# A change to a kernel

A Trainium2 kernel in Tile for eight cores. Each change is traced through the code before it is run; then its result is given, and at the end why.

## The inputs

From the reference program:

~~~python
D_MODEL = 1024
BATCH = 1
SEQ = 1024
DEPTH = 2
N_HEADS = 16
N_KV_HEADS = 4
HEAD_DIM = 64
GROUP = N_HEADS // N_KV_HEADS
ATTN_WIDTH = N_HEADS * HEAD_DIM
KV_WIDTH = N_KV_HEADS * HEAD_DIM
WINDOW = 128
BLOCK = 128
ATTN_IN = 2 * ATTN_WIDTH + 2 * KV_WIDTH
POOL_WIDTH = D_MODEL
POOL_WINDOWS = (2, 4, 8, 16)
N_POOL_GROUPS = len(POOL_WINDOWS)
POOL_GC = POOL_WIDTH // N_POOL_GROUPS
POOL_IN = 2 * POOL_WIDTH
N_MIXERS = 2
N_A = (DEPTH + 1) // 2
N_B = DEPTH // 2
EPS = 1e-6
DEPTH_2 = 1
GRID_W = 64
N_META = 16
NA_HEADS = 8
NA_HEAD_DIM = 64
NA_WIDTH = NA_HEADS * NA_HEAD_DIM
NA_WIN_H = 8
NA_WIN_W = 16
HG_HEADS = 4
HG_DK = 128
HG_DV = 128
HG_KDIM = HG_HEADS * HG_DK
HG_VDIM = HG_HEADS * HG_DV
HG_CHUNK = 16
D_FF = 4 * D_MODEL
IN_SPLIT = (NA_WIDTH, NA_WIDTH, NA_WIDTH,
            HG_KDIM, HG_KDIM, HG_KDIM, HG_VDIM, HG_VDIM,
            D_MODEL, D_MODEL)
IN_COLS = sum(IN_SPLIT)
_drawn_inputs = setup_float32
def setup_float32(seed=0):
    out = dict(first_inputs(seed))
    for name, value in second_inputs(seed + 1).items():
        if name != "x":
            out[name + "_2"] = value
    return out
def setup_float32(seed=0):
    import zlib
    import numpy as np
    out = dict(_drawn_inputs(seed))
    spreads = {}
    factors = {'attn_sinks': 8.0, 'hg_norm_2': 3.246, 'na_rpb_2': 8.0, 'hg_lb_logits_2': 3.477}
    for name, (base, spread) in spreads.items():
        noise = np.random.default_rng([zlib.crc32(name.encode()), seed]).standard_normal(out[name].shape)
        drawn = base * np.exp(spread * noise) if base else spread * noise
        out[name] = __import__('jax').numpy.asarray(drawn.astype(out[name].dtype))
    for name, factor in factors.items():
        out[name] = (out[name] * factor).astype(out[name].dtype)
    return out
def setup_inputs():
    return {k: jnp.asarray(v).astype(jnp.bfloat16) for k, v in setup_float32(0).items()}
~~~

## The kernel

This version passes the check below. Parts that the changes do not touch are left out, as marked.

~~~python
import ml_dtypes
import numpy as np
import concourse.bass as bass
import concourse.tile as tile
from concourse import mybir
from concourse.kernels.custom_comms.mesh import (
    tile_mesh_allgather_device,
    tile_mesh_alltoall_device,
)
from concourse.kernels.custom_comms.operand import get_peer_info
from concourse.libnrt import (
    TRN2_NUM_CORES_PER_NODE,
    PhysicalAddress,
    logical_to_physical_core_id,
)
BF = mybir.dt.bfloat16
F32 = mybir.dt.float32
U16 = mybir.dt.uint16
ACT = mybir.ActivationFunctionType
ALU = mybir.AluOpType
AX = mybir.AxisListType
G = [list(range(8))]
EPS = 1e-6
NEG = -1e30
NRING = 10
T2 = 17
T4 = 9
LEVELS = (1, 2, 4, 8, 16, 32, 64)
def input_shard_spec():
    return {}
def _consts():
# ... lines 32 to 45 left out
    for r in range(8):
        for gi, w in enumerate((2, 4, 8, 16)):
            for t in range(128):
                cnt = min(r * 128 + t + 1, w)
                for s in range(t - w + 1, t + 1):
                    if s >= 0:
                        bands[r, s, gi, t] += 1.0 / cnt
                    elif r > 0:
                        halo[r, 16 * (r - 1) + 16 + s, gi, t] += 1.0 / cnt
                bands[r, t, gi, t] -= 1.0
    c["bands"] = bands.astype(b)
    c["halo"] = halo.astype(b)
# ... lines 58 to 75 left out
        same = (i // (2 * h)) == (j // (2 * h))
# ... lines 77 to 89 left out
def kernel(tc, ins, outs):
    nc = tc.nc
    v, s, pe, gp, sy = nc.vector, nc.scalar, nc.tensor, nc.gpsimd, nc.sync
    C = {k: nc.inline_tensor(a, name="cst_" + k) for k, a in _consts().items()}
# ... lines 94 to 96 left out
    with contextlib.ExitStack() as ctx:
        P = lambda name, bufs: ctx.enter_context(tc.sbuf_pool(name=name, bufs=bufs))
# ... lines 99 to 102 left out
        psum = ctx.enter_context(tc.psum_pool(name="psum", bufs=6))
        psumt = ctx.enter_context(tc.psum_pool(name="psumt", bufs=2))
        dpool = ctx.enter_context(tc.tile_pool(name="dram", bufs=1, space=bass.MemoryType.DRAM))
        ctx.enter_context(nc.allow_non_contiguous_dma(reason="per-core columns and small tables"))
        ctx.enter_context(tc.manual_schedule())
        def mm_bank():
            return psum.tile([128, 512], F32, name="mm", tag="mm")
        def tr_bank():
            return psumt.tile([128, 1024], BF, name="tr", tag="tr")
        def t2(name, shape=(128, 8, 128), dt=BF):
            return ap.tile(list(shape), dt, name=name, tag="t2", bufs=T2)
        def t4(name, shape=(128, 1024), dt=F32):
            return ap.tile(list(shape), dt, name=name, tag="t4", bufs=T4)
        def wtile():
            return wp.tile([128, 8, 512], BF, name="w", tag="w")
        def kpn(src, p=128):
            return src.rearrange("(k p) n -> p k n", p=p)
        def wload(src, c0, n=512):
            t = wtile()
            sy.dma_start(out=t[:, :, :n], in_=kpn(src[:, c0 : c0 + n]))
            return t
        X = ins["x"][0]
# ... lines 125 to 127 left out
        mhalf = cp.tile([128, 4], F32, name="mhalf")
        gp.memset(mhalf[:], -0.5)
        warm = cp.tile([128, 4], F32, name="warm")
        s.activation(warm[:], mhalf[:], ACT.Tanh)
        ident = cp.tile([128, 128], BF, name="ident")
        s.dma_start(out=ident[:], in_=C["ident"][:])
        zt = ap.tile([23, 64], BF, name="zt")
        gp.memset(zt[:], 0.0)
        s.dma_start(out=zt[4:19, 17:48], in_=ins["na_rpb_2"][0, bass.ds(pid, 1)].rearrange("o a b -> (o a) b"))
        rows = cp.tile([44, 128], BF, name="rows")
        s.dma_start(out=rows[0:16], in_=ins["norm_g"][:].rearrange("i (k p) -> (i k) p", p=128))
        swa = cp.tile([128, 512], BF, name="swa")
# ... lines 140 to 143 left out
        ipar = cp.tile([128, 128], BF, name="ipar")
        s.dma_start(out=ipar[:], in_=C["ipar"][bass.ds(pid, 1)].rearrange("o p n -> (o p) n"))
        parity = cp.tile([128, 2], F32, name="parity")
        s.dma_start(out=parity[:], in_=C["par"][bass.ds(pid, 1)].rearrange("o p n -> (o p) n"))
        CT = dpool.tile([3, 16, 23, 32], BF, name="CT")
        def row_load(i, vec):
            n = 4 if i == 5 else 8
            sy.dma_start(out=rows[8 * i : 8 * i + n], in_=vec.rearrange("(k p) -> k p", p=128))
        W1 = ins["attn_w_in"][0]
        W2 = ins["pool_w_in"][0]
        WI = ins["w_in_2"][0]
        w_q = [wload(W1, 0)]
        w_kv = wload(W1, 1024)
        sink = cp.tile([128, 16], BF, name="sink")
# ... lines 158 to 165 left out
        bands = cp.tile([128, 4, 128], BF, name="bands")
        sy.dma_start(out=bands[:], in_=C["bands"][bass.ds(pid, 1)].rearrange("o p g n -> (o p) g n"))
        halo = cp.tile([128, 4, 16], BF, name="halo")
# ... lines 169 to 172 left out
        lbl = ap.tile([128, 2], BF, name="lbl")
# ... lines 174 to 181 left out
        fg = cp.tile([128, 1024], BF, name="fg")
        sy.dma_start(out=fg[:], in_=ins["final_g"][:].partition_broadcast(128))
        w_o2 = [wload(ins["pool_w_out"][0], 0), wload(ins["pool_w_out"][0], 512)]
        nab = cp.tile([128, 6, 384], BF, name="nab")
        def bias_rows(hh):
            for rl in range(8):
                d0 = 4 + rl - 4 * hh
                gp.dma_start(
                    out=nab[rl * 16 : rl * 16 + 16, hh * 3 : hh * 3 + 3, :].rearrange("p c (a b) -> p c a b", a=12),
                    in_=CT[:, :, d0 : d0 + 12, :].rearrange("c p a b -> p c a b"),
                )
        gT = cp.tile([128, 44], F32, name="gT")
        gcol = {}
        def put_gcol(r0, r1, names):
            tb = tr_bank()
            pe.transpose(tb[:, 0:r1], rows[0:r1], ident[0:r1, 0:r1])
            v.tensor_copy(gT[:, r0:r1], tb[:, r0:r1])
            for i, name in enumerate(names):
                gcol[name] = gT[:, r0 + 8 * i : r0 + 8 * i + (4 if name == "hg" else 8)]
        def sq(parts, n=128, eng="s"):
            ss = sp.tile([128, 2], F32, name="ss", tag="ss", bufs=4)
            for i, a in enumerate(parts):
                junk = sp.tile([128, 1024], BF, name="junk", tag="junk", bufs=1)
                w = a.shape[-1]
                if eng == "s":
                    s.activation(junk[:n, 0:w], a, ACT.Square, scale=1.0 / 32, accum_out=ss[:n, i : i + 1])
                else:
                    v.scalar_tensor_tensor(junk[:n, 0:w], a, 1.0 / 1024, a, ALU.mult, ALU.mult, accum_out=ss[:n, i : i + 1])
            return ss
        def rstd(ss, n=128, parts=2):
            if parts == 1:
                v.tensor_scalar(ss[:n, 0:1], ss[:n, 0:1], EPS, None, ALU.add)
            else:
                v.tensor_scalar(ss[:n, 0:1], ss[:n, 0:1], ss[:n, 1:2], EPS, ALU.add, ALU.add)
            if parts == 3:
                v.tensor_tensor(ss[:n, 0:1], ss[:n, 0:1], ss[:n, 2:3], ALU.add)
            r = sp.tile([128, 1], F32, name="r", tag="r", bufs=4)
            gp.tensor_tensor(r[:n], ss[:n, 0:1], mhalf[:n, 0:1], ALU.pow)
            return r
        halves = [slice(0, 512), slice(512, 1024)]
        def to_T(src, r, gname, out3, n=128, split=True):
            h = scaled(src, r, n, split)
            transposed(h, gname, out3, n)
        def scaled(src, r, n=128, split=True):
            h = sp.tile([128, 1024], BF, name="h", tag="h", bufs=2)
            v.tensor_scalar(h[:n, halves[0]], src[:, halves[0]], r[:n], None, ALU.mult)
            if split:
                s.activation(h[:n, halves[1]], src[:, halves[1]], ACT.Copy, scale=r[:n])
            else:
                v.tensor_scalar(h[:n, halves[1]], src[:, halves[1]], r[:n], None, ALU.mult)
            return h
        def transposed(h, gname, out3, n=128):
            tbs = [tr_bank(), tr_bank()]
            for k in range(8):
                pe.transpose(tbs[k // 4][:, (k % 4) * n : (k % 4) * n + n], h[:n, k * 128 : (k + 1) * 128], ident[:n, :n])
            for i in range(2 if n < 128 else 1):
                v.tensor_tensor(
                    out3[:, 4 * i : 4 * i + 4], tbs[i][:, 0 : 4 * n].rearrange("p (k n) -> p k n", k=4),
                    gcol[gname][:, 4 * i : 4 * i + 4, None].to_broadcast([128, 4, n]), ALU.mult,
                )
            if n == 128:
                for k in range(4):
                    s.activation(out3[:, 4 + k], tbs[1][:, k * n : k * n + n], ACT.Copy, scale=gcol[gname][:, 4 + k : 5 + k])
        def silu2(dst, src, n=512):
            th = sp.tile([128, 512], F32, name="th", tag="th", bufs=2)
            s.activation(th[:, :n], src, ACT.Tanh, scale=0.5)
            v.scalar_tensor_tensor(dst, th[:, :n], 1.0, src, ALU.add, ALU.mult)
        hT = t4("hT", (128, 8, 256), BF)
        def square(src, dst):
            junk = sp.tile([128, 1024], BF, name="junk", tag="junk", bufs=1)
            s.activation(junk[:, 0 : src.shape[-1]], src, ACT.Square, scale=1.0 / 32, accum_out=dst)
        def sq2(x):
            ss = sp.tile([128, 2], F32, name="ss", tag="ss", bufs=4)
            square(x[:, halves[0]], ss[:, 0:1])
            junk2 = sp.tile([128, 512], F32, name="junk2", tag="th", bufs=2)
            v.scalar_tensor_tensor(junk2[:], x[:, halves[1]], 1.0 / 1024, x[:, halves[1]], ALU.mult, ALU.mult, accum_out=ss[:, 1:2])
            return ss
# ... lines 259 to 274 left out
        def proj_T(w, hx):
            b = mm_bank()
            for j in range(4):
                for k in range(8):
                    pe.matmul(b[:, j * 128 : j * 128 + 128], w[:, k, j * 128 : j * 128 + 128], hx[:, k, :], start=k == 0, stop=k == 7)
            return b
        hO = hT[:, :, 128:256]
        def q_evac(c, b):
            s.activation(flat(qT[:, 4 * c : 4 * c + 4, :]), b[:], ACT.Copy, scale=0.125)
        nsink = cp.tile([128, 16], F32, name="nsink")
        v.tensor_scalar(nsink[:], sink[:], -1.0, None, ALU.mult)
        st = {}
        def att_m(u):
            c, two = divmod(u, 2)
            ll = slice(64 * two, 64 * two + 64)
            nm = sp.tile([128, 4], F32, name="nm", tag="nm")
            hs = nsink[:].rearrange("p (c j t) -> p c t j", c=2, t=2)[:, c, two]
            banks = []
            for jp in range(2):
                sb_ = mm_bank()
                pe.matmul(sb_[:], ident[:], swa[:], start=True, stop=False, skip_group_check=True)
                for ji in range(2):
# ... lines 297 to 304 left out
            es = sp.tile([128, 4], F32, name="es", tag="es")
            v.tensor_tensor(es[:], nm[:], hs, ALU.subtract)
            st[u] = banks, nm, es
        def att_e(u):
            banks, nm, es = st[u]
            pr = sp.tile([128, 4, 256], BF, name="pr", tag="pr", bufs=2)
            den = sp.tile([128, 4], F32, name="den", tag="den")
            for i in range(4):
                s.activation(pr[:, i], banks[i // 2][:, (i % 2) * 256 : (i % 2) * 256 + 256], ACT.Exp, bias=nm[:, i : i + 1], accum_out=den[:, i : i + 1])
            s.activation(es[:], es[:], ACT.Exp)
            st[u] = pr, den, es
        def att_n(u):
            pr, den, es = st[u]
            v.tensor_tensor(den[:], den[:], es[:], ALU.add)
            rd = sp.tile([128, 4], F32, name="rd", tag="rd")
            v.reciprocal(rd[:], den[:])
            for j in range(4):
                v.tensor_scalar(pr[:, j], pr[:, j], rd[:, j : j + 1], None, ALU.mult)
        def att_t(u):
            pr = st[u][0]
            tb = tr_bank()
            for j in range(4):
                for b in range(2):
                    pe.transpose(tb[:, (2 * j + b) * 128 : (2 * j + b) * 128 + 128], pr[:, j, b * 128 : b * 128 + 128], ident[:])
            pts = sp.tile([128, 1024], BF, name="pts", tag="pts", bufs=2)
            v.tensor_copy(pts[:], tb[:])
            st[u] = pts
        def att_o(u):
            c, two = divmod(u, 2)
            pts = st[u]
            if two == 0:
                st["ob"] = mm_bank()
            ob = st["ob"]
            for j in range(4):
# ... lines 339 to 345 left out
        def att_y(c):
            v.scalar_tensor_tensor(flat(yT[:, 4 * c : 4 * c + 4, :]), st["ob"][:], 0.5, flat(szT[:, 4 * c : 4 * c + 4, :]), ALU.mult, ALU.mult)
        qb = proj_T(w_q[0], hO)
        kTs = [ap.tile([128, 2, 256], BF, name=f"kT{i}", tag="t2", bufs=T2) for i in range(2)]
        for c in range(2):
            kb = mm_bank()
            for k in range(8):
                pe.matmul(kb[:, 0:256], w_kv[:, k, c * 128 : c * 128 + 128], hT[:, k, :], start=k == 0, stop=k == 7)
# ... lines 354 to 369 left out
        vt = t2("vt", (128, 2, 256))
        vb = mm_bank()
        for b in range(2):
            for k in range(8):
# ... lines 374 to 390 left out
        PC = [(0, slice(0, 512)), (1, slice(512, 768)), (1, slice(768, 1024))]
        def cols_mm(xT, w, ks, banks, i):
            n, cs = PC[i]
            o = slice(cs.start - 512 * n, cs.stop - 512 * n)
            for k in ks:
                pe.matmul(banks[i][:, o], xT[:, k, :], w[n][:, k, o], start=k == 0, stop=k == 7)
            return i, cs, banks[i][:, o]
        def first_half(xT, w):
            banks = [mm_bank() for _ in PC]
            for i in range(3):
                cols_mm(xT, w, range(4), banks, i)
            return banks
        def second_half(xT, w, banks):
            for i in range(3):
                yield cols_mm(xT, w, range(4, 8), banks, i)
        att_t(3)
        x1_banks = [mm_bank() for _ in PC]
        cols_mm(yT, w_o1, range(4), x1_banks, 0)
        att_o(3)
# ... lines 410 to 413 left out
        ss_x1 = sp.tile([128, 4], F32, name="ss_x1", tag="ss1")
# ... lines 415 to 420 left out
        lb = ap.tile([128, 4], F32, name="lb")
# ... lines 422 to 430 left out
        for n in range(2):
            b = mm_bank()
            for k in range(8):
                pe.matmul(b[:], h1T[:, k, :], w_u[n][:, k, :], start=k == 0, stop=k == 7)
            (s.copy, v.tensor_copy)[n](u[:, halves[n]], b[:])
        amT = ap.tile([128, 8, 16], BF, name="amT")
# ... lines 437 to 441 left out
        def after(d, trigger):
            tc.add_manual_dep(
                d.ins, trigger.ins.name,
                mybir.DependencyInfo(mybir.DependencyClass.Sync, mybir.DependencyReason.DATA),
                reason="the gather goes first",
            )
        wtp = ap.tile([128, 8, 768], BF, name="wtp", tag="t12", bufs=1)
# ... lines 449 to 452 left out
        ):
            d = sy.dma_start(out=wtp[:, :, dst : dst + n], in_=kpn(WI[:, bass.ds(pid * 64 + src, n)]))
            after(d, halo_trig)
        sy.dma_start(out=wtp[:, :, 384:512], in_=kpn(WI[:, bass.ds((pid // 2) * 128 + 3072, 128)]))
        for i in range(2):
            sy.dma_start(out=wtp[:, :, 512 + 128 * i : 640 + 128 * i], in_=kpn(WI[:, bass.ds(pid * 128 + 4096 + 1024 * i, 128)]))
        w_g = wload(WI, 3584)
        namt = wtile()
        namv = namt[:].rearrange("p a b -> p (a b)")[:, 0:2304].rearrange("p (c n) -> p c n", c=6)
        sy.dma_start(out=namv, in_=C["nam"][:])
        jrev = cp.tile([128, 128], BF, name="jrev")
        sy.dma_start(out=jrev[:], in_=C["jrev"][:])
        lvl = cp.tile([128, 11, 32], U16, name="lvl")
        sy.dma_start(out=lvl[:], in_=C["lvl"][:])
        nfg = cp.tile([128, 1024], BF, name="nfg")
# ... lines 468 to 471 left out
        for c in range(2):
            spz = t2("spz", (128, 4, 128))
            zb = proj_T(w_pz[c], h1T)
            if c == 0:
                pb, hb = [mm_bank(), mm_bank()], mm_bank()
                pb4 = [t[:].rearrange("p (c n) -> p c n", c=4) for t in pb]
                hb8 = hb[:, 0:128].rearrange("p (c n) -> p c n", c=8)
# ... lines 479 to 482 left out
                hh16 = sp.tile([128, 8, 16], F32, name="hh16", tag="hh16", bufs=1)
# ... lines 484 to 493 left out
        for c in range(2):
            b = mm_bank()
            for j in range(4):
                g, m = (4 * c + j) // 2, (4 * c + j) % 2
                for k in range(2):
                    pe.matmul(b[:, j * 128 : j * 128 + 128], w_mix[:, 2 * g + k, m * 128 : m * 128 + 128], pT[:, 2 * g + k, :], start=k == 0, stop=k == 1)
            v.scalar_tensor_tensor(flat(y2T[:, 4 * c : 4 * c + 4, :]), b[:], 0.5, flat(szs[:, 4 * c : 4 * c + 4, :]), ALU.mult, ALU.mult)
        x2_banks = [mm_bank() for _ in PC]
        x2, y2 = t4("x2"), t4("y2")
        ss1 = sp.tile([128, 4], F32, name="ss1", tag="ss1")
        ss2 = sp.tile([128, 4], F32, name="ss2", tag="ss2")
# ... lines 505 to 515 left out
        ra = sp.tile([128, 1], F32, name="ra", tag="ra")
        gp.tensor_tensor(ra[:], ss2[:, 0:1], mhalf[:, 0:1], ALU.pow)
        rx = sp.tile([128, 1], F32, name="rx", tag="rx")
        gp.tensor_tensor(rx[:], ss1[:, 0:1], mhalf[:, 0:1], ALU.pow)
        aT = t2("aT")
        to_T(y2[:], ra, "nx", aT[:])
        aTp = [t4(f"aT{i}", (128, 8, 2, 128), BF) for i in range(4)]
        with tc.collective(replica_groups=G, shared_outs=[a[:] for a in aTp], sems=4) as cc:
            for i in range(4):
                cc.remote_dma_broadcast_einops(aTp[i][:], aT[:, 2 * i : 2 * i + 2, :], remote_sem=cc.sems[i], repeat="R p k t -> S p R k t")
            trig = cc.last_trigger
            for i in range(4):
                cc.wait_inc(cc.sems[i], 16, acquire=[aTp[i][:]])
        x3 = t4("x3")
        v.tensor_scalar(x3[:], y2[:], rx[:], None, ALU.mult)
# ... lines 531 to 534 left out
        NT = 1040
        u_ = t4("u_", (128, NT))
        nak = t2("nak", (64, NT))
        ivm = ap.tile([16, 128], BF, name="ivm")
        nvm2 = ap.tile([128, 128], BF, name="nvm2")
        gp.memset(nvm2[:], 0.0)
        prs = [ap.tile([128, 512], BF, name=f"prn{i}") for i in range(3)]
        for i in range(3):
            gp.memset(prs[i][:, 400:512], 0.0)
        b = mm_bank()
        for t in range(2):
            for k in range(8):
                pe.matmul(b[:, t * 16 : t * 16 + 16], wtp[:, k, t * 128 : t * 128 + 128], amT[:, k, :], start=k == 0, stop=k == 7)
        v.tensor_copy(nak[:, 0:16], b[hi, 0:16])
        s.activation(u_[:, 0:16], b[:, 16:32], ACT.Tanh, scale=0.5)
        b = mm_bank()
        for k in range(8):
            pe.matmul(b[0:16, 0:192], amT[:, k, :], wtp[:, k, 320:512], start=k == 0, stop=k == 7)
        for t in range(2):
            v.tensor_scalar(nvm2[0:16, 64 * t : 64 * t + 64], b[0:16, 0:64], parity[0:16, t : t + 1], None, ALU.mult)
# ... lines 555 to 557 left out
        def wload2(out, src):
            h = out.shape[1] // 2
            d = sy.dma_start(out=out[:, 0:h], in_=src[:, 0:h])
            sy.dma_start(out=out[:, h:], in_=src[:, h:])
            if not first:
                after(d, trig)
                first.append(d)
        def full(src, c0):
            t = wtile()
            wload2(t[:], kpn(src[:, c0 : c0 + 512]))
            return t
# ... lines 569 to 573 left out
        wload2(w_nav, kpn(ins["w_na_out_2"][0]))
        w_ow = [full(ins["w_o_2"][0], 512 * n) for n in range(2)]
        w_up = [full(ins["w_up_2"][0], 512 * n) for n in range(8)]
        w_dn = []
        for n in range(8):
            t = wtile()
            wload2(rows4(t), kpn(ins["w_down_2"][0][512 * n : 512 * n + 512, :]))
            w_dn.append(t)
        naq, qq, iv = t2("naq", (64, 1024)), t2("qq", (128, 1024)), t2("iv")
        def tp(m0, half):
            b = mm_bank()
            for k in range(8):
                pe.matmul(b[:], wtp[:, k, m0 : m0 + 128], aTp[k // 2][:, 4 * half : 4 * half + 4, k % 2, :], start=k == 0, stop=k == 7)
            return b
        F, Sx, Px = t4("F", (128, NT)), t4("Sx", (128, NT)), t4("Px", (128, NT))
        kk = t2("kk", (128, 1024))
        W0 = (0, 8, 24, 32)
        nvw = [t2(f"nvw{i}", (128, 2, 4, 4, 32)) for i in range(2)]
        lb_, c_, lbc, nc_ = (lb[:, i : i + 1] for i in range(4))
        gp.memset(Sx[hi, 0:16], 0.0)
        gp.memset(Px[lo, 0:16], 0.0)
        bq = [mm_bank(), mm_bank()]
        for kp in range(4):
            for half in range(2):
                for k in (2 * kp, 2 * kp + 1):
                    pe.matmul(bq[half][:], wtp[:, k, 256:384], aTp[kp][:, 4 * half : 4 * half + 4, k % 2, :], start=k == 0, stop=k == 7)
        ths = []
        for half in range(2):
            th = sp.tile([128, 512], F32, name="th", tag="th", bufs=2)
            s.activation(th[lo], bq[half][lo, :], ACT.Tanh, scale=0.5)
            ths.append(th)
        tots = {1: F}
        def tot_of(h):
            n0 = 0 if h <= 8 else 16
            tot = tots[h]
            tv = tot[:, n0 // h :].rearrange("p (b two) -> p b two", two=2) if h > 1 else tot[:].rearrange("p (b two) -> p b two", two=2)
            return tv
        def next_tot(h):
            tv = tot_of(h)
            nb = tv.shape[1]
            nt = ap.tile([128, nb], F32, name=f"tot{h}")
            v.tensor_tensor(nt[:, :, None], tv[:, :, 0:1], tv[:, :, 1:2], ALU.mult)
            tots[2 * h] = nt
        def nv_windows(half):
            b3 = bq[half][hi, :].rearrange("p (a r c) -> p a r c", r=4, c=64)
            for g in range(4):
                s.copy(nvw[half][hi, :, g], b3[:, :, :, W0[g] : W0[g] + 32])
        for half in range(2):
            cs = halves[half]
            v.scalar_tensor_tensor(qq[lo, cs], ths[half][lo], 1.0, bq[half][lo, :], ALU.add, ALU.mult)
            gp.tensor_copy(qq[hi, cs], qq[lo, cs])
        nv_windows(0)
        for half in range(2):
            cs = halves[half]
            c0 = 16 + 512 * half
            zs = slice(0 if half == 0 else c0, c0 + 512)
            ps = slice(c0, c0 + 512)
            bz = tp(128, half)
            s.activation(u_[:, ps], bz[:], ACT.Tanh, scale=0.5)
            v.tensor_scalar(F[:, zs], u_[:, zs], lb[:, 1:2], lb[:, 2:3], ALU.mult, ALU.add)
            gp.tensor_tensor(Px[lo, ps], qq[lo, cs], F[lo, ps], ALU.mult)
            s.activation(Px[hi, zs], u_[hi, zs], ACT.Identity, scale=lb[hi, 3:4], bias=lb[hi, 1:2])
            v.tensor_tensor(Sx[hi, ps], qq[hi, cs], F[hi, ps], ALU.mult)
            v.tensor_scalar(Sx[lo, zs], u_[lo, zs], lb[lo, 3:4], lb[lo, 1:2], ALU.mult, ALU.add)
            if half == 0:
                nv_windows(1)
        next_tot(1)
        q3 = qq[:].rearrange("p (c t) -> p c t", c=8)
        k3 = kk[:].rearrange("p (c t) -> p c t", c=8)
        def kk_copy():
            s.activation(kk[:], u_[:, 16:], ACT.Identity, scale=lb[:, 3:4], bias=lb[:, 1:2])
        def qk(half):
            lev["qk", half] = tp(0, half)
        def qk_out(half):
            cs = halves[half]
            b = lev["qk", half]
            s.activation(
                naq[:, cs].rearrange("p (g r c) -> p r g c", g=4, r=8),
                b[lo, :].rearrange("p (r g c) -> p r g c", g=4, r=8), ACT.Copy, scale=0.125,
            )
            s.copy(nak[:, 16 + 512 * half : 528 + 512 * half], b[hi, :])
        def ivs(half):
            b = lev["iv", half] = mm_bank()
            for j in range(4):
                for k in range(8):
                    pe.matmul(b[:, j * 128 : j * 128 + 128], aTp[k // 2][:, 4 * half + j, k % 2, :], wtp[:, k, 384:512], start=k == 0, stop=k == 7)
        def iv_out(half):
            s.copy(flat(iv[:, 4 * half : 4 * half + 4, :]), lev["iv", half][:])
        At, KsT, Qin = t2("At"), t2("KsT"), t2("Qin")
        Ac = ap.tile([128, 8, 32], BF, name="Ac", tag="t1", bufs=1)
        kmT = ap.tile([64, 16], BF, name="kmT")
        lev = {}
        def level(h, fwd=None, bwd=None):
            n0 = 0 if h <= 8 else 16
            nb = (NT - n0) // (2 * h)
            fl = lambda t: t[:, n0:].rearrange("p (b two h) -> p b two h", two=2, h=h)
            T = t2(f"T{h}", (128, NT))
            if h < 64:
                v.tensor_copy(fl(T)[:, :, 0], fl(Sx)[:, :, 0])
                s.copy(fl(T)[:, :, 1], fl(Px)[:, :, 1])
            tv = tot_of(h)
            e1, e0 = (tv[:, :, t : t + 1].to_broadcast([128, nb, h]) for t in (1, 0))
            if h < 64:
                gp.tensor_tensor(fl(Px)[:, :, 1], fl(Px)[:, :, 1], e0, ALU.mult)
                if fwd:
                    level_out(fwd, (0,))
                v.tensor_tensor(fl(Sx)[:, :, 0], fl(Sx)[:, :, 0], e1, ALU.mult)
            else:
                f3 = lambda t: t.rearrange("p c (two h) -> p c two h", two=2)
                Ko, Qo = f3(KsT[:]), f3(Qin[:])
                gp.tensor_tensor(Qo[lo, :, 1], fl(Px)[lo, :, 1], e0[lo], ALU.mult)
                s.copy(Ko[lo, :, 1], fl(Sx)[lo, :, 1])
                s.copy(Ko[hi, :, 0], fl(Px)[hi, :, 0])
                v.tensor_tensor(Ko[lo, :, 0], fl(Sx)[lo, :, 0], e1[lo], ALU.mult)
                v.tensor_tensor(Ko[hi, :, 1], fl(Px)[hi, :, 1], e0[hi], ALU.mult)
                v.tensor_copy(fl(T)[:, :, 0], fl(Sx)[:, :, 0])
                s.copy(fl(T)[:, :, 1], fl(Px)[:, :, 1])
            if 1 < h < 64:
                next_tot(h)
            if fwd:
                level_out(fwd, (1,))
            if h == 16:
                gp.tensor_copy(kmT[:], Sx[lo, 0:16])
            lev[h] = T
        def q_in():
            fl = lambda t: t[:, 16:].rearrange("p (b two h) -> p b two h", two=2, h=64)
            e1 = tot_of(64)[:, :, 1:2].to_broadcast([128, 8, 64])
            Qo = Qin[:].rearrange("p c (two h) -> p c two h", two=2)
            v.tensor_tensor(Qo[hi, :, 0], fl(Sx)[hi, :, 0], e1[hi], ALU.mult)
            s.copy(Qo[hi, :, 1], fl(Sx)[hi, :, 1])
            s.copy(Qo[lo, :, 0], fl(Px)[lo, :, 0])
        def level_mm(h):
            T3 = lev[h][:, 16:].rearrange("p (c t) -> p c t", c=8)
            bf, bb = mm_bank(), mm_bank()
            w = max(h, 32)
            for c in range(8):
                o = slice(c * w, c * w + w)
                for blk in range(128 // (2 * h) if h >= 32 else 4):
                    if h >= 32:
                        r0, r1 = 2 * h * blk, 2 * h * blk + h
                        pe.matmul(bf[r0 : r0 + h, o], T3[lo, c, r0 : r0 + h], T3[lo, c, r1 : r1 + h], start=True, stop=True)
                        pe.matmul(bb[r1 : r1 + h, o], T3[hi, c, r1 : r1 + h], T3[hi, c, r0 : r0 + h], start=True, stop=True)
                    else:
                        r0 = 32 * blk
                        pe.matmul(bf[r0 : r0 + 32, o], T3[lo, c, r0 : r0 + 32], T3[lo, c, r0 : r0 + 32], start=True, stop=True)
                        pe.matmul(bb[r0 : r0 + 32, o], T3[hi, c, r0 : r0 + 32], T3[hi, c, r0 : r0 + 32], start=True, stop=True)
            lev[h] = (bf, bb, w)
        def level_out(h, ts=(0, 1)):
            w = lev[h][2]
            for t in ts:
                bk = lev[h][t]
                b3 = bk[:, 0 : 8 * w].rearrange("p (c n) -> p c n", c=8)
                if h >= 32:
                    for blk in range(64 // h):
                        r = (2 * h * blk, 2 * h * blk + h)
                        (s.copy if t == 0 else v.tensor_copy)(At[r[t] : r[t] + h, :, r[1 - t] : r[1 - t] + h], b3[r[t] : r[t] + h])
                elif h == 1 and t == 0:
                    v.tensor_copy(Ac[:], b3)
                else:
                    n = 2 * (16, 8, 4, 2, 1).index(h) + t
                    v.copy_predicated(Ac[:], lvl[:, n : n + 1, :].to_broadcast([128, 8, 32]), b3)
        def diag_mm():
            b = mm_bank()
            for c in range(8):
                for blk in range(4):
                    r0 = 32 * blk
                    pe.matmul(b[r0 : r0 + 32, c * 32 : c * 32 + 32], k3[:, c, r0 : r0 + 32], q3[:, c, r0 : r0 + 32], start=True, stop=True)
            lev["d"] = b
        def diag_out():
            v.copy_predicated(Ac[:], lvl[:, 10:11, :].to_broadcast([128, 8, 32]), lev["d"][:, 0:256].rearrange("p (c n) -> p c n", c=8))
        def merge():
            for blk in range(4):
                r = slice(32 * blk, 32 * blk + 32)
                (v.tensor_copy, s.copy)[blk % 2](At[r, :, 32 * blk : 32 * blk + 32], Ac[r])
        vw = [t2(f"vw{i}", (128, 2, 4, 128)) for i in range(2)]
        ona = t2("ona", (128, 8, 128))
        k3n = nak[:, 16:].rearrange("p (r c) -> p r c", c=64)
        ona4 = ona[:].rearrange("p s (r c) -> p (s r) c", c=64)
        na = {}
        def na_v():
            lev["vw"] = [tr_bank(), tr_bank()]
            for rb in range(4):
                for g in range(4):
                    o = ((rb % 2) * 4 + g) * 128
                    for t in (0, 64):
                        pe.transpose(lev["vw"][rb // 2][:, o + t : o + t + 64], nvw[rb // 2][hi, rb % 2, g].rearrange("p r c -> p (r c)"), ipar[hi, t : t + 64])
        def vw_out(i):
            s.copy(vw[i][:].rearrange("p a b n -> p (a b n)"), lev["vw"][i][:])
        def na_s(i):
            hh, g = divmod(i, 4)
            cv = (0, 1, 1, 2)[g]
            b = mm_bank()
            lq = naq[:, i * 128 : i * 128 + 128]
            pe.matmul(b[:, 0:384], jrev[:], nab[:, hh * 3 + 2 - cv, :], start=True, stop=False, skip_group_check=True)
            pe.matmul(b[:, 0:384], lq, k3n[:, 4 * hh : 4 * hh + 12, W0[g] : W0[g] + 32], start=False, stop=True, skip_group_check=True)
            pe.matmul(b[:, 384:400], lq, nak[:, 0:16], start=True, stop=True, skip_group_check=True)
            na[i] = b
        def na_m(i):
            nm = sp.tile([128, 1], F32, name="nm1", tag="nm1")
            v.tensor_reduce(nm[:], na[i][:, 0:400], AX.X, ALU.max, negate=True)
            na[i] = na[i], nm
        def na_e(i):
            b, nm = na[i]
            pr = prs[i % 3]
            den = sp.tile([128, 1], F32, name="den1", tag="den1")
            s.activation(pr[:, 0:400], b[:, 0:400], ACT.Exp, bias=nm[:], accum_out=den[:])
            na[i] = pr, den
        def na_n(i, eng=None):
            pr, den = na[i]
            rd = sp.tile([128, 1], F32, name="rd1", tag="rd1")
            v.reciprocal(rd[:], den[:])
            (eng or v).tensor_scalar(pr[:, 0:400], pr[:, 0:400], rd[:], None, ALU.mult)
        def na_t(i):
            pr = na[i][0]
            tb = tr_bank()
            for j in range(4):
                pe.transpose(tb[:, j * 128 : j * 128 + 128], pr[:, j * 128 : j * 128 + 128], ident[:])
            na[i] = tb
        def na_c(i, cpy=None):
            tb = na[i]
            pt = sp.tile([128, 512], BF, name="ptn", tag="ptn", bufs=3)
            (cpy or s.copy)(pt[:], tb[:, 0:512])
            na[i] = pt, tb
        def na_o(i, cpy=None):
            hh, g = divmod(i, 4)
            pt, tb = na[i]
            ob = tb[:, 512:768].bitcast(F32)
            for j in range(3):
                pe.matmul(ob, vw[(hh + j) // 2][:, (hh + j) % 2, g, :], pt[:, j * 128 : j * 128 + 128], start=j == 0, stop=False, skip_group_check=True)
            pe.matmul(ob, nvm2[:], pt[:, 384:512], start=False, stop=True, skip_group_check=True)
            (cpy or v.tensor_copy)(
                ona4[:, 8 * hh : 8 * hh + 8, 16 * g : 16 * g + 16], ob.rearrange("p (r c) -> p r c", r=8)
            )
        tgl = [t2(f"tgl{i}") for i in range(2)]
        def gate(gi, half):
            lev["g", gi, half] = tp(512 + 128 * gi, half)
        def gate_out(gi, half):
            b = lev["g", gi, half]
            s.activation(tgl[gi][:, 4 * half : 4 * half + 4, :], b[:].rearrange("p (r t) -> p r t", r=4), ACT.Tanh, scale=0.5)
        Kst, Sb, oh = t2("Kst"), t2("Sb"), t2("oh")
        Dc = ap.tile([128, 8], F32, name="Dc")
        km = ap.tile([16, 64], BF, name="km")
        St = t4("St", (128, 8, 128))
        def state_dc():
            tot = tots[128] = ap.tile([128, 8], F32, name="tot128")
            t64 = tot_of(64)
            gp.tensor_tensor(tot[:, :, None], t64[:, :, 0:1], t64[:, :, 1:2], ALU.mult)
            gp.tensor_copy(Dc[lo], tot[lo])
            for j in range(8):
                gp.tensor_copy(Dc[hi, j : j + 1], tot[hi, 7 - j : 8 - j])
            gp.memset(St[hi, 0, :], 0.0)
            gp.memset(Sb[hi, 7, :], 0.0)
        def km_t():
            lev["km"] = tr_bank()
            pe.transpose(lev["km"][0:16, 0:64], kmT[:], ident[lo, 0:64])
        def km_out():
            s.copy(km[:], lev["km"][0:16, 0:64])
        def s0_mm():
            lev["s0"] = lev["km"][:, 512:768].bitcast(F32)
            pe.matmul(lev["s0"][lo], km[:], ivm[:], start=True, stop=True)
        def s0_out():
            s.copy(St[lo, 0, :], lev["s0"][lo])
        def state_t():
            tbs = [tr_bank(), tr_bank()]
            for i, c in enumerate((0, 7, 1, 6, 2, 5, 3, 4)):
                pe.transpose(tbs[i // 4][:, (i % 4) * 128 : (i % 4) * 128 + 128], KsT[:, c, :], ident[:])
            v.tensor_copy(flat(Kst[:, 0:4]), tbs[0][:, 0:512])
            s.copy(flat(Kst[:, 4:8]), tbs[1][:, 0:512])
        def state_u():
            U = [mm_bank(), mm_bank()]
            slot = {0: 0, 7: 1, 1: 2, 6: 3, 2: 4, 5: 5, 3: 6, 4: 7}
            for j in range(7):
                for half, c in ((lo, j), (hi, 7 - j)):
                    pe.matmul(U[j // 4][half, (j % 4) * 128 : (j % 4) * 128 + 128], Kst[:, slot[c], half], iv[:, c, :], start=True, stop=True)
            lev["U"] = U
        def scan(j):
            v.scalar_tensor_tensor(St[:, j + 1, :], St[:, j, :], Dc[:, j : j + 1], lev["U"][j // 4][:, (j % 4) * 128 : (j % 4) * 128 + 128], ALU.mult, ALU.add)
            s.copy(Sb[hi, 6 - j], St[hi, j + 1])
            if j in (2, 4, 6):
                a = {2: 0, 4: 4, 6: 6}[j]
                v.tensor_copy(Sb[lo, a : j + 2], St[lo, a : j + 2])
        def state_out():
            bA, bB = mm_bank(), mm_bank()
            for i, c in enumerate((3, 4, 2, 5, 1, 6, 0, 7)):
                b = (bA, bB)[i // 4]
                o = slice((c - 2) * 128, (c - 1) * 128) if i < 4 else slice((c % 4) * 128 if c < 2 else (c - 4) * 128, ((c % 4) + 1) * 128 if c < 2 else (c - 3) * 128)
                pe.matmul(b[:, o], At[:, c, :], iv[:, c, :], start=True, stop=False)
                pe.matmul(b[:, o], Qin[:, c, :], Sb[:, c, :], start=False, stop=True)
            s.activation(flat(oh[:, 2:6, :]), bA[:], ACT.Copy, scale=0.5)
            v.tensor_scalar(flat(oh[:, 0:2, :]), bB[:, 0:256], 0.5, None, ALU.mult)
            v.tensor_scalar(flat(oh[:, 6:8, :]), bB[:, 256:512], 0.5, None, ALU.mult)
        tg = [t2(f"tg{i}") for i in range(2)]
        onr = t2("onr")
        onp = t2("onp", (128, 4, 128))
        ohr = t2("ohr")
        a2a = lambda o, i_: tile_mesh_alltoall_device(tc, o, i_, "R P S F -> S P R F", replica_groups=G)
        ohr4 = ohr[:].rearrange("p (h two) n -> p h two n", two=2)
        onr4 = onr[:].rearrange("p (h two) n -> p h two n", two=2)
        o4 = t2("o4", (128, 4, 128), F32)
        ssq = sp.tile([128, 4], F32, name="ssq", tag="ssq")
        rq = sp.tile([128, 4], F32, name="rq", tag="rq")
        og, ogT = t2("og", (128, 512)), t2("ogT", (128, 4, 128))
        tbs = t4("tbs", (128, 8, 128))
        w_hgv = rows4(w_hg)
        def hg_sum():
            v.tensor_tensor(o4[:], ohr4[:, :, 0], ohr4[:, :, 1], ALU.add)
            for i in range(4):
                junk = sp.tile([128, 1024], BF, name="junk", tag="junk", bufs=1)
                if i < 2:
                    s.activation(junk[:, 0:128], o4[:, i], ACT.Square, scale=128**-0.5, accum_out=ssq[:, i : i + 1])
                else:
                    v.scalar_tensor_tensor(og[:, i * 128 : i * 128 + 128], o4[:, i], 1.0 / 128, o4[:, i], ALU.mult, ALU.mult, accum_out=ssq[:, i : i + 1])
        def hg_rstd():
            v.tensor_scalar(ssq[:], ssq[:], EPS, None, ALU.add)
            gp.tensor_tensor(rq[:], ssq[:], mhalf[:], ALU.pow)
            for i in range(4):
                if i < 2:
                    v.tensor_scalar(og[:, i * 128 : i * 128 + 128], o4[:, i], rq[:, i : i + 1], None, ALU.mult)
                else:
                    s.activation(og[:, i * 128 : i * 128 + 128], o4[:, i], ACT.Copy, scale=rq[:, i : i + 1])
        def hg_norm():
            tb = tr_bank()
            for i in range(4):
                pe.transpose(tb[:, i * 128 : i * 128 + 128], og[:, i * 128 : i * 128 + 128], ident[:])
            v.tensor_tensor(flat(ogT[:]), tb[:, 0:512], flat(sgh[:]), ALU.mult)
        def hg_proj(n):
            bh = mm_bank()
            for j in range(4):
                o = slice(j * 128, j * 128 + 128)
                for k in range(4):
                    pe.matmul(bh[:, o], w_hgv[:, k, 512 * n + j * 128 : 512 * n + j * 128 + 128], ogT[:, k, :], start=k == 0, stop=k == 3)
            v.scalar_tensor_tensor(tbs[:, 4 * n : 4 * n + 4], tg[1][:, 4 * n : 4 * n + 4, :], 1.0, bh[:].rearrange("p (j t) -> p j t", j=4), ALU.add, ALU.mult)
        vc = v.tensor_copy
        qk(0)
        qk(1)
        level(1)
        qk_out(0)
        level_mm(1)
        ivs(0)
        level(2)
        qk_out(1)
        level_mm(2)
        ivs(1)
        level(4, fwd=1)
        iv_out(0)
        na_v()
        level_mm(4)
        gate(1, 0)
        level(8, fwd=2)
        iv_out(1)
        vw_out(0)
        level_mm(8)
        na_s(0)
        level(16, fwd=4)
        vw_out(1)
        gate_out(1, 0)
        level_mm(16)
        na_s(1)
        level(32, fwd=8)
        kk_copy()
        na_m(0)
        na_e(0)
        level_mm(32)
        gate(1, 1)
        level_out(16)
        km_t()
        km_out()
        s0_mm()
        level(64)
        s0_out()
        na_m(1)
        na_e(1)
        na_n(0)
        level_mm(64)
        state_dc()
        state_t()
        gate_out(1, 1)
        level_out(32)
        state_u()
        na_t(0)
        na_s(2)
        scan(0)
        na_c(0)
        scan(1)
        na_n(1)
        scan(2)
        na_o(0)
        na_t(1)
        q_in()
        diag_mm()
        na_m(2)
        na_c(1)
        na_s(3)
        na_e(2)
        level_out(64)
        scan(3)
        scan(4)
        diag_out()
        merge()
        na_n(2)
        na_o(1)
        na_t(2)
        scan(5)
        scan(6)
        na_c(2)
        na_m(3)
        state_out()
        a2a(ohr[:], oh[:])
        na_e(3)
        na_o(2)
        na_s(4)
        na_s(5)
        na_n(3)
        na_m(4)
        na_t(3)
        na_e(4)
        na_c(3)
        na_s(6)
        na_n(4)
        na_m(5)
        na_o(3)
        na_t(4)
        na_e(5)
        na_c(4)
        na_s(7)
        na_n(5)
        na_m(6)
        na_o(4)
        na_t(5)
        na_e(6)
        na_c(5)
        na_n(6)
        na_m(7)
        na_o(5)
        na_t(6)
        na_e(7)
        na_c(6)
        gate(0, 0)
        na_n(7)
        hg_sum()
        na_o(6)
        na_t(7)
        na_c(7)
        hg_rstd()
        na_o(7)
        a2a(onr[:], ona[:])
        hg_norm()
        gate(0, 1)
        gate_out(0, 0)
        a2a(tg[1][:], tgl[1][:])
        hg_proj(0)
        gate_out(0, 1)
        a2a(tg[0][:], tgl[0][:])
        hg_proj(1)
        v.tensor_tensor(onp[:], onr4[:, :, 0], onr4[:, :, 1], ALU.add)
        mixT = t2("mixT")
        x4 = t4("x4")
        x4_banks = [mm_bank() for _ in PC]
        for n in range(2):
            bn = mm_bank()
            for j in range(4):
                o = slice(j * 128, j * 128 + 128)
                for k in range(4):
                    pe.matmul(bn[:, o], w_nav[:, k, 512 * n + j * 128 : 512 * n + j * 128 + 128], onp[:, k, :], start=k == 0, stop=k == 3)
            tas = sp.tile([128, 4, 128], F32, name="tas", tag="th", bufs=2)
            v.scalar_tensor_tensor(tas[:], tg[0][:, 4 * n : 4 * n + 4, :], 1.0, bn[:].rearrange("p (j t) -> p j t", j=4), ALU.add, ALU.mult)
            v.tensor_tensor(mixT[:, 4 * n : 4 * n + 4], tas[:], tbs[:, 4 * n : 4 * n + 4], ALU.add)
        for i in range(3):
            cols_mm(mixT, w_ow, range(4), x4_banks, i)
        ss4 = sp.tile([128, 4], F32, name="ss4", tag="ss1")
        for i, cs, b in second_half(mixT, w_ow, x4_banks):
            v.scalar_tensor_tensor(x4[:, cs], b, 0.5, x3[:, cs], ALU.mult, ALU.add)
            square(x4[:, cs], ss4[:, i : i + 1])
        mT = t2("mT")
        to_T(x4[:], rstd(ss4, parts=3), "nm", mT[:])
        fall = [t4(f"fall{i}", (128, 8, 256), BF) for i in range(4)]
        for a in fall:
            gp.memset(a[:], 0.0)
        hid = ap.tile([128, 32, 128], BF, name="hid", tag="t12", bufs=1)
        for n in range(8):
            b = proj_T(w_up[n], mT)
            rl = sp.tile([128, 512], F32, name="rl", tag="th", bufs=2)
            s.activation(rl[:], b[:], ACT.Relu)
            v.tensor_tensor(flat(hid[:, 4 * n : 4 * n + 4, :]), rl[:], b[:], ALU.mult)
        x5, y5 = t4("x5"), t4("y5")
        ss5 = sp.tile([128, 4], F32, name="ss5", tag="ss1")
        x5_banks = [mm_bank() for _ in PC]
        def down(i, ks):
            n, cs = PC[i]
            o = slice(cs.start - 512 * n, cs.stop - 512 * n)
            for k in ks:
                pe.matmul(x5_banks[i][:, o], hid[:, k, :], rows4(w_dn[k // 4])[:, k % 4, cs], start=k == 0, stop=k == 31)
            return cs, x5_banks[i][:, o]
        for k in range(24):
            for i in range(3):
                down(i, [k])
        for i in range(3):
            cs, bk = down(i, range(24, 32))
            v.tensor_tensor(x5[:, cs], bk, x4[:, cs], ALU.add)
            square(x5[:, cs], ss5[:, i : i + 1])
            v.tensor_tensor(y5[:, cs], x5[:, cs], nfg[:, cs], ALU.mult)
        r = rstd(ss5, parts=3)
        fins = [t2(f"fin{i}", (128, 256)) for i in range(4)]
        for i in range(4):
            cs = slice(256 * i, 256 * i + 256)
            if i % 2 == 0:
                v.tensor_scalar(fins[i][:], y5[:, cs], r[:], None, ALU.mult)
            else:
                s.activation(fins[i][:], y5[:, cs], ACT.Copy, scale=r[:])
        with tc.collective(replica_groups=G, shared_outs=[a[:] for a in fall], sems=4) as cc:
            for arm in tc.SwitchCoreId([mybir.EngineType.Pool], n=4 * TRN2_NUM_CORES_PER_NODE):
                rank = arm.logical % 8
                dst = PhysicalAddress.from_phys(
                    logical_to_physical_core_id(arm.logical - rank, arm.node_id_4, trn_type="TRN2")
                )
                peer = get_peer_info(arm.pa, dst)
                for i in range(4):
                    cc.remote_dma(
                        fall[i][:, rank, :], fins[i][:], remote_sem=cc.sems[i],
                        pid=peer.peer_pid, routing_id=peer.peer_routing_id, dma_engine_mask=peer.peer_dma_mask,
                    )
                if rank == 0:
                    for i in range(4):
                        cc.wait_inc(cc.sems[i], 96, acquire=[fall[i][:]])
        for i in range(4):
            (sy, s)[i % 2].dma_start(out=outs[0][0][:, 256 * i : 256 * i + 256].rearrange("(r p) n -> p r n", p=128), in_=fall[i][:])
~~~

## The check

Each version is built for the chip and then run in the instruction-level simulator with its race detector on. The run must end, and the outputs must be finite and agree with the reference within bounds. A version can fail by a data race, a semaphore race, a deadlock, NaN or inf, wrong values, a read of memory that it has not written, or a refusal by the build. The simulator fills memory that was never written with NaN and refuses most reads of bytes that still belong to an earlier tile. Tile gives a tile its slot at its first write; tiles of one tag take their slots in the order in which the code first writes them, while other ready work may be reordered; a deadlock over slots is found when the kernel is built.

## Change 1, to the kernel above

~~~diff
--- before.py
+++ after.py
@@ -652,9 +652,11 @@
                 b[lo, :].rearrange("p (r g c) -> p r g c", g=4, r=8), ACT.Copy, scale=0.125,
             )
             s.copy(nak[:, 16 + 512 * half : 528 + 512 * half], b[hi, :])
-        def ivs(half):
-            b = lev["iv", half] = mm_bank()
-            for j in range(4):
+        def ivs(half, js=range(4)):
+            if 0 in js:
+                lev["iv", half] = mm_bank()
+            b = lev["iv", half]
+            for j in js:
                 for k in range(8):
                     pe.matmul(b[:, j * 128 : j * 128 + 128], aTp[k // 2][:, 4 * half + j, k % 2, :], wtp[:, k, 384:512], start=k == 0, stop=k == 7)
         def iv_out(half):
@@ -806,7 +808,14 @@
             )
         tgl = [t2(f"tgl{i}") for i in range(2)]
         def gate(gi, half):
-            lev["g", gi, half] = tp(512 + 128 * gi, half)
+            for p in range(2):
+                gate_part(gi, half, p)
+        def gate_part(gi, half, p):
+            if p == 0:
+                lev["g", gi, half] = mm_bank()
+            b, m0 = lev["g", gi, half], 512 + 128 * gi
+            for k in range(4 * p, 4 * p + 4):
+                pe.matmul(b[:], wtp[:, k, m0 : m0 + 128], aTp[k // 2][:, 4 * half : 4 * half + 4, k % 2, :], start=k == 0, stop=k == 7)
         def gate_out(gi, half):
             b = lev["g", gi, half]
             s.activation(tgl[gi][:, 4 * half : 4 * half + 4, :], b[:].rearrange("p (r t) -> p r t", r=4), ACT.Tanh, scale=0.5)
@@ -913,117 +922,122 @@
         level(2)
         qk_out(1)
         level_mm(2)
-        ivs(1)
+        ivs(1, (0, 1))
         level(4, fwd=1)
         iv_out(0)
+        level_mm(4)
+        ivs(1, (2, 3))
+        level(8, fwd=2)
+        level_mm(8)
+        iv_out(1)
         na_v()
-        level_mm(4)
-        gate(1, 0)
-        level(8, fwd=2)
-        iv_out(1)
+        level(16, fwd=4)
         vw_out(0)
-        level_mm(8)
+        level_mm(16)
         na_s(0)
-        level(16, fwd=4)
-        vw_out(1)
-        gate_out(1, 0)
-        level_mm(16)
         na_s(1)
         level(32, fwd=8)
-        kk_copy()
         na_m(0)
         na_e(0)
         level_mm(32)
-        gate(1, 1)
+        km_t()
+        gate_part(1, 0, 0)
+        na_n(0)
         level_out(16)
-        km_t()
+        level(64)
         km_out()
-        s0_mm()
-        level(64)
-        s0_out()
         na_m(1)
         na_e(1)
-        na_n(0)
+        s0_mm()
+        gate_part(1, 0, 1)
+        s0_out()
+        vw_out(1)
         level_mm(64)
         state_dc()
         state_t()
-        gate_out(1, 1)
+        na_n(1)
+        na_t(0)
         level_out(32)
         state_u()
-        na_t(0)
-        na_s(2)
+        gate_out(1, 0)
+        gate_part(1, 1, 0)
         scan(0)
         na_c(0)
         scan(1)
-        na_n(1)
+        na_s(2)
         scan(2)
         na_o(0)
         na_t(1)
+        kk_copy()
         q_in()
+        level_out(64)
         diag_mm()
         na_m(2)
         na_c(1)
         na_s(3)
         na_e(2)
-        level_out(64)
+        gate_part(1, 1, 1)
         scan(3)
         scan(4)
         diag_out()
         merge()
         na_n(2)
         na_o(1)
-        na_t(2)
         scan(5)
         scan(6)
-        na_c(2)
         na_m(3)
         state_out()
+        na_t(2)
         a2a(ohr[:], oh[:])
+        na_c(2)
         na_e(3)
+        gate_out(1, 1)
+        na_s(4)
         na_o(2)
-        na_s(4)
-        na_s(5)
         na_n(3)
         na_m(4)
         na_t(3)
         na_e(4)
+        na_s(5)
         na_c(3)
-        na_s(6)
+        gate_part(0, 0, 0)
         na_n(4)
         na_m(5)
         na_o(3)
         na_t(4)
         na_e(5)
+        na_s(6)
         na_c(4)
-        na_s(7)
+        gate_part(0, 0, 1)
         na_n(5)
         na_m(6)
         na_o(4)
         na_t(5)
         na_e(6)
+        na_s(7)
         na_c(5)
+        gate_part(0, 1, 0)
         na_n(6)
         na_m(7)
         na_o(5)
         na_t(6)
         na_e(7)
         na_c(6)
-        gate(0, 0)
+        gate_out(0, 0)
+        gate_part(0, 1, 1)
+        hg_sum()
         na_n(7)
-        hg_sum()
         na_o(6)
         na_t(7)
+        hg_rstd()
         na_c(7)
-        hg_rstd()
+        gate_out(0, 1)
         na_o(7)
+        a2a(tg[1][:], tgl[1][:])
+        hg_norm()
         a2a(onr[:], ona[:])
-        hg_norm()
-        gate(0, 1)
-        gate_out(0, 0)
-        a2a(tg[1][:], tgl[1][:])
+        a2a(tg[0][:], tgl[0][:])
         hg_proj(0)
-        gate_out(0, 1)
-        a2a(tg[0][:], tgl[0][:])
         hg_proj(1)
         v.tensor_tensor(onp[:], onr4[:, :, 0], onr4[:, :, 1], ALU.add)
         mixT = t2("mixT")
~~~

### Trace

1. Hunks in order.
 - `ivs` gains `js`; it takes its `mm` bank only if `0 in js`, and otherwise reuses `lev["iv", half]`.
 - `gate` is split into `gate_part(gi, half, p)`: `p == 0` takes the `mm` bank and runs k 0..3, `p == 1` runs k 4..7. `gate_out` is unchanged.
 - The call list is reordered. `ivs(1)` and the gates are cut up. `na_v`, `vw_out`, `km_t`, `s0_mm`, `kk_copy`, `level_out(64)`, `na_t(0)`, `na_t(2)`, the `na_s` calls and the gate outputs move. The `tg[1]` exchange now precedes the `onr` one. Touched: `mm` (6 banks), `tr` (2), `t2` (17), `t4` (9).

2. Split of `ivs(1)`. Trip j=0 takes the bank; j=1 writes columns 128..255. The second call, js=(2,3), finds the same bank. Does `start` at j=2, k=0 damage j=0 and j=1? The Trainium skill's PSUM page says `first_mm` clears bits over the bank × quadrants, not data. Groups j=0 and j=1 already ended at k=7, so their data stays. `iv_out(1)` comes after both parts and reads 512 written columns.

3. Split gates. Part 0: k=0 with start, then k=1..3. Part 1: k=4..7, stop at 7. Does anything else start in that bank between the parts? For gate (1,0) the matmul written between is `s0_mm`, in a `tr` bank. For (1,1): scans, `na_s(2)`, `na_t(1)`, `diag_mm`, `na_s(3)`, each in its own tile, one bank per `[128, 512]` F32. No other group's `start` reaches the bank, so the partial sum survives. All four (gi, half) pairs get part 0, part 1, then `gate_out`, in that order. Interleaved groups in separate banks also appear in `x1_banks`, which has no `skip_group_check`. Operands equal those of the old `tp`.

4. `mm` banks, live count in code order.
 - Q0, Q1, bf1, bb1, I0: `qk_out(0)` is before bf1, so four remain. `qk_out(1)` frees Q1. bf2, bb2 and I1 make six: {bf1, bb1, I0, bf2, bb2, I1}.
 - `level(4, fwd=1)` frees bf1, bb1; `iv_out(0)` frees I0. bf4, bb4 bring five. `level(8, fwd=2)` frees bf2, bb2; bf8, bb8 bring five: {I1, bf4, bb4, bf8, bb8}.
 - `iv_out(1)` and `level(16, fwd=4)` leave {bf8, bb8}. bf16, bb16, na0, na1 make six. `level(32, fwd=8)` frees two, `na_e(0)` one. bf32, bb32 make five, and `gate_part(1, 0, 0)` six: {bf16, bb16, na1, bf32, bb32, g10}.
 - `level_out(16)` and `na_e(1)` leave {bf32, bb32, g10}. bf64, bb64: five. `level_out(32)`: three. U0, U1: five. `gate_out(1, 0)`: four. g11: five. `na_s(2)`: six.
 - `level_out(64)`: four. diag: five. `na_s(3)`: six. `na_e(2)`, `scan(3)`, `diag_out`, `scan(6)` leave {g11, na3}; bA, bB make four.
 - Afterwards at most an `na` bank or two and a gate bank are live.
 Never more than six, and each release is written before the allocation that needs it. If the slots were taken strictly in turn, g10 would want bf16, whose reader `level_out(16)` comes later in the text. That reader is on DVE and needs only `level_mm(16)`, `na_n(0)` and other earlier work, so no circle forms.

5. `tr` banks. vw0, vw1 fill both. `km_t` needs `vw_out(0)`, which is now before `level_mm(16)`. `vw_out(1)` moved late: does anything need vw1's bank first? The next takers are the two of `state_t`, written after both `s0_out` and `vw_out(1)`. `na_t(0)` follows the `v.tensor_copy` of `state_t`; `na_t(1)` follows `s.copy`. `na_t(2)` follows `na_o(0)` and `na_o(1)`; `na_t(3)` follows `na_o(2)`, and so on to `hg_norm` after `na_o(7)`. Two banks suffice.

6. `vw` before its reader: `na_o(0)` reads vw[0] and vw[1]; both `vw_out` calls are written earlier. `na_v` reads `nvw`, filled by `nv_windows(0)` and `(1)` before the level chain.

7. `kk_copy` moved past St's first write. `s0_out` now writes `St` while `u_` must still live. `t4` slots before `level(1)`: x3, aTp0..3, u_, F, Sx, Px = 9 of 9. Can St find a slot? F is read by `next_tot(1)` and by `tot_of(1)` inside `level(1)`; afterwards `tot_of` uses the `tot{h}` tiles. F is therefore free long before `s0_out`, and St takes it. `u_` has no writer after the F loop, so kk has the same values. `kk_copy` precedes `diag_mm`, its only reader through `k3`. `tbs` comes after Sx, Px and u_ are finished.

8. `t2` count with kk late. At `kk_copy`: nak, naq, qq, iv, vw0, vw1, KsT, Qin, Sb, At, tgl1, ona and kk are 13. Kst makes 14 if its release lags, and a left-out `sgh` (its declaration is not shown) would make 15. The limit is 17. After `state_out`, iv, At, KsT, Qin and Sb go; the tail adds oh, ohr, o4, og, tgl0, tg, onr, ogT, onp, mixT, mT and fin0..3, never all live together, and stays below that peak.

9. Level chain. Each `fwd` finds its banks: `level(8, fwd=2)` after `level_mm(2)`, `level(16, fwd=4)` after `level_mm(4)`, `level(32, fwd=8)` after `level_mm(8)`. `level_out(16)` finishes the level writes of Ac before `diag_out` and `merge`. `level_out(64)` is before `state_out`. `kmT` is written in `level(16)` on gpsimd, and `km_t` comes after it; `km_out` precedes `s0_mm`; St[lo, 0] and `state_dc` precede `scan(0)`.

10. `na` chain. For every i: s, m, e, n, t, c, o remain in order; for i=0: `na_s(0)`, `na_m(0)`, `na_e(0)`, `na_n(0)`, `na_t(0)`. `prs[0]` is rewritten at `na_e(3)`, after `na_t(0)`. `den1` has at most as many live as before, since `na_n(0)` now precedes `na_e(1)`.

11. Exchanges. Order is ohr, tg[1], onr, tg[0] on all cores alike. tgl1 is complete after `gate_out(1, 1)`, tgl0 after `gate_out(0, 1)`, and ona after `na_o(7)`. `hg_proj(0)` reads tg[1] after its exchange; onr and tg[0] are read later still. Could gpsimd block on something only a later peer step supplies? Each core sends before moving to the next exchange, and no later gpsimd op feeds an earlier send. The pow of `hg_rstd` is written before the tg[1] exchange.

12. Weighing. No fault was found. The riskiest new access is St's first write with `u_` still live in a full `t4` tag, closed by F's last reader in `level(1)`. Next is the six-bank peak at `gate_part(1, 0, 0)`, closed by `na_e(0)` written before it. What remains is the tightness of the slots and the unseen lines; the forecast is a pass.

Verdict before the run: it passes the check (chance of passing: 87 in 100).

### Result

The version passed the check.

## Why change 1 passed

A near version deadlocked:

~~~text
concourse.bass_interp.DeadlockException: Deadlock detected!
Tile w_1122 (needed by I-1123, InstDMACopy from kernel.py::560) is waiting for a slot of tag 'w' (without tag= or offset=, a tile's tag is its name) of pool 'weights' (bufs=10); all of that tag's slots are held by w_1092, w_1095, w_1098, w_1101, w_1104, w_1107, w_1110, w_1113, w_1116, w_1119.
Tile mm_1920 (needed by I-1921, InstMatmult from kernel.py::769) is waiting for a slot of tag 'mm' (without tag= or offset=, a tile's tag is its name) of pool 'psum' (bufs=6); all of that tag's slots are held by mm_1808, mm_1838, mm_1839, mm_1893, mm_1894, mm_1909.
[cut]
~~~

From that version to this one:

~~~diff
--- before.py
+++ after.py
@@ -960,4 +960,5 @@
         level_out(32)
         state_u()
+        gate_out(1, 0)
         gate_part(1, 1, 0)
         scan(0)
@@ -970,4 +971,5 @@
         kk_copy()
         q_in()
+        level_out(64)
         diag_mm()
         na_m(2)
@@ -975,7 +977,5 @@
         na_s(3)
         na_e(2)
-        level_out(64)
         gate_part(1, 1, 1)
-        gate_out(1, 0)
         scan(3)
         scan(4)
~~~

The place that decides is the six `mm` banks around `gate_part(1, 1, 0)` and `na_s(2)`, one of several peaks of six. After `level_out(32)` the live banks are the gate (1,0) bank and the two of `level_mm(64)`; `state_u()` makes five. `gate_out(1, 0)` frees one, so g11 and `na_s(2)` bring six. `level_out(64)` then frees two before `diag_mm()` and `na_s(3)` return to six.

In the near version `gate_out(1, 0)` stood after `gate_part(1, 1, 1)`. Then g10, two level-64 banks, U0, U1 and g11 are six held banks. That fits the six holders in the message. Counted from the hunk headers of the first diff, line 769 is the first matmul of `na_s`, and `na_s(2)` is the call that asks next, so `mm_1920` is its bank. Every release sits behind that allocation: `gate_out(1, 0)` and the `s.copy` of `level_out(64)` follow `na_e(2)` on ScalarE, and the `v.tensor_copy` of `level_out(64)` and `scan(3)` follow `na_m(2)` on VectorE. Both wait for `na_s(2)`. With each queue kept in written order (by `tc.manual_schedule()`) the circle closes, and the six holders in the message show that no release was moved ahead; the slot limit comes from the message. The waiting `w_1122` is likely a consequence: weight readers stand behind the stuck matmul.

The move of `level_out(64)` alone would not have freed a bank before `na_s(2)` (not run).

On a chip. No chip run of this version is shown, and a pass in the simulator leaves that open.

The trace in hindsight. The forecast was right. Step 4 decided it: "`gate_out(1, 0)`: four. g11: five. `na_s(2)`: six" recounts correctly, and so do its other totals up to `state_out`. Its line on what follows, "an `na` bank or two and a gate bank", is wrong: `gate_part(0, 1, 0)` is written before `gate_out(0, 0)`, so two gate banks are live beside that of `na_s(7)`, and the later `x4_banks` are not counted. Neither exceeds six. Step 3's list between the parts of gate (1,1), "scans, `na_s(2)`, `na_t(1)`, `diag_mm`, `na_s(3)`", leaves out `na_o(0)`, whose four matmuls write the `tr` bank of `na_t(0)`; its conclusion holds. Step 12 ranks the first write of St above the bank count; the near run shows that the banks at `na_s(2)` were the closer risk, and the step names the six-bank peak only at `gate_part(1, 0, 0)`. Step 8 counts `KsT` as live at `kk_copy` and until `state_out`, though its last readers, the transposes of `state_t`, are written earlier; the count is one too high, which is harmless. Step 8 rested on the left-out `sgh`, and step 11 on the unprinted body of the exchange; the pass settles both for the checker only.

To carry over. When matmul groups are cut up and moved in a hand-ordered schedule, count live PSUM tiles at every allocation, and check that some release stands ahead of it on its own engine's queue without depending on that allocation.
